# A change to a kernel

A Trainium2 kernel in raw Bass. Each change is traced through the code before it is run; then its result is given, and at the end why.

## The inputs

From the reference program:

~~~python
D_MODEL = 1024
BATCH = 1
SEQ = 256
DEPTH = 1
D_RNN = D_MODEL
N_LRU_BLOCKS = 16
LRU_BLOCK = D_RNN // N_LRU_BLOCKS
CONV_WIDTH = 4
LRU_C = 8.0
N_HEADS = 16
HEAD_DIM = 64
N_KV_GROUPS = 4
HEADS_PER_GROUP = N_HEADS // N_KV_GROUPS
D_ATTN = N_HEADS * HEAD_DIM
D_KV = N_KV_GROUPS * HEAD_DIM
CMP_LEN = 32
CMP_STRIDE = 16
CMP_HIDDEN = 256
SEL_LEN = 64
SEL_TOPK = 16
WINDOW = 512
Q_BLOCK = 64
FORCE_SCORE = 1e4
R_SEL = SEL_LEN // CMP_STRIDE
R_CMP = CMP_LEN // CMP_STRIDE
ALIBI_MAX_BIAS = 8.0
D_FF = 2816
D_PLE = 256
NORM_EPS = 1e-6
_IN_SIZES = (D_RNN, D_RNN, D_ATTN, D_KV, D_KV, D_KV, D_KV, D_KV, D_KV, 3 * N_HEADS, D_MODEL, D_MODEL)
D_IN = sum(_IN_SIZES)
IN_SPLITS = tuple(int(c) for c in np.cumsum(_IN_SIZES)[:-1])
DEPTH_2 = 2
N_A_LAYERS = DEPTH_2 // 2
N_B_LAYERS = DEPTH_2 - N_A_LAYERS
DN_ALPHA = (2.0 * DEPTH_2) ** 0.25
DN_BETA = (8.0 * DEPTH_2) ** -0.25
LN_EPS = 1e-5
HEAD_NORM_EPS = 1e-6
MIX_WIDTH = D_MODEL
MEM_LEN = 256
MEM_HEADS = 4
def setup_inputs(seed=0):
    out = dict(first_inputs(seed))
    for name, value in second_inputs(seed + 1).items():
        if name != "x":
            out[name + "_2"] = value
    return out
def setup_inputs(seed=0):
    import zlib
    import numpy as np
    out = dict(_drawn_inputs(seed))
    spreads = {}
    factors = {'lru_ba': 8.0,
     'lru_bx': 6.978,
     'cmp_pos_k': 24.531,
     'cmp_pos_v': 4.184,
     'ple_b_gate': 8.0,
     'a_b_gate_2': 8.0,
     'a_norm_g_2': 20.153}
    for name, (base, spread) in spreads.items():
        noise = np.random.default_rng([zlib.crc32(name.encode()), seed]).standard_normal(out[name].shape)
        drawn = base * np.exp(spread * noise) if base else spread * noise
        out[name] = jnp.asarray(drawn.astype(out[name].dtype))
    for name, factor in factors.items():
        out[name] = (out[name] * factor).astype(out[name].dtype)
    return out
~~~

## The kernel

This version passes the check below. Parts that the changes do not touch are left out, as marked.

~~~python
from contextlib import ExitStack
import numpy as np
import concourse.bass as bass
from concourse import mybir
F32 = mybir.dt.float32
U32 = mybir.dt.uint32
F32R = mybir.dt.float32r
ALU = mybir.AluOpType
ACT = mybir.ActivationFunctionType
AX = mybir.AxisListType.X
P = 128
D = 1024
S = 256
# ... lines 14 to 19 left out
HEADS, HD, GROUPS = 16, 64, 4
NCMP = 15
# ... lines 22 to 24 left out
GH, GDK, GDV = 4, 96, 192
# ... lines 26 to 32 left out
GBUF = 8
# ... lines 34 to 161 left out
def routing_parts():
    parts = []
    for g, slots in enumerate(((16, 18, 20), (29, 32, 35), (42, 46, 50)), 1):
        parts += [(slot, (part, 0, 0, TH * g)) for slot, part in zip(slots, ("keys", "pairs", "experts"))]
    for g in range(TURNS):
        parts += [(54 + 18 * g + 6 * i, (part, 0, 1, TH * g)) for i, part in enumerate(("keys", "pairs", "experts"))]
    for o in range(NT):
        b = P * (o + 1)
        for g, slots in enumerate(((98, 101, 104), (111, 115, 119), (125, 133, 138), (144, 149, 154))):
            parts += [(b + slot, (part, 1, o, TH * g)) for slot, part in zip(slots, ("keys", "pairs", "experts"))]
# ... lines 172 to 192 left out
def memory_rounds():
    rounds = []
    for kind, u in pipelined(len(MEM_UNITS)):
        if kind == "score" or u + (2 if kind == "turn" else 3) >= len(rounds):
# ... lines 197 to 207 left out
def job_plan():
    ids, drains, banks = {}, [], []
    state = {"bank": 0, "of": 8}
    def plan(stage, n, drain, fixed=None):
        for i in range(n):
            ids[(stage, i)] = len(drains)
            drains.append(drain)
            if fixed is None:
                banks.append(state["bank"])
                state["bank"] = (state["bank"] + 1) % state["of"]
            else:
                banks.append(fixed[i % len(fixed)])
    plan("xT_mix", 4, "dve")
    plan("xr", 4, "act")
    plan("kc", 1, "dve")
    plan("vc", 1, "dve")
    plan("k_sel", 1, "act")
    plan("k_win", 1, "act")
    plan("lru_r", 4, "act")
# ... lines 227 to 234 stand in the diff
    plan("cmp_score", 4, "dve")
    for kind, u in attention_order():
        for key in attention_jobs(kind, u):
            ids[key] = len(drains)
            drains.append("dve" if kind in ("score", "gate", "value") else "act")
# ... lines 240 to 255 left out
    def plan_steps(steps, prefix, suffix, per_score):
        for kind, u in steps:
            for i in range(per_score if kind == "score" else 1):
                ids[(f"{prefix}_{kind}{suffix}", 2 * u + i)] = len(drains)
                drains.append({"score": "dve", "turn": "act", "value": "dve"}[kind])
# ... lines 261 to 273 left out
    state.update(bank=0, of=4)
    plan_steps(pipelined(len(MEM_UNITS)), "mem", "0", 2)
    plan("gla_r", 4, "act", [4, 5, 6, 7])
    state.update(bank=0, of=8)
# ... lines 278 to 288 left out
    state.update(bank=0, of=2)
    attention = 0
    by_slot = pe_steps()
    for n in range(len(PASSES) * P + 1):
# ... lines 293 to 296 left out
        for name, what in by_slot.get(n, []):
# ... lines 298 to 315 left out
            if name[:4] in ("dil_", "mem_") and name[4:] in ("score", "turn", "value") and n >= P:
                o, u = what
                jobs = 1 if name[4:] != "score" else 2 if name[0] == "m" else o + 1
                for i in range(jobs):
                    plan(f"{name}1_{o}_{u}_{i}", 1, "act" if name[4:] == "turn" else "dve", [(2, 3, *beside)[attention % 4]])
# ... lines 321 to 329 left out
    before, last = [], {}
# ... lines 331 to 346 left out
def slots_of_rows(w):
    k, n = w.shape
    per = max(1, SLOT // n)
    out = []
    for c in range(0, k, per * P):
        blk = w[c:c + per * P]
        out.append(blk.reshape(-1, P, n).transpose(1, 0, 2).reshape(P, -1))
    return out
# ... lines 355 to 364 left out
def weight_slots(a):
# ... lines 366 to 371 left out
    mem_k = [slots_of_columns(a["w_mem_kv_2"][l][:, :256]) for l in range(2)]
    mem_v = [slots_of_rows(a["w_mem_kv_2"][l][:, 256:]) for l in range(2)]
    out += slots_of_columns(block_order(z["xr"]))
    out += slots_of_columns(z["kc"]) + slots_of_columns(z["vc"])
    out += slots_of_columns(z["ks"]) + slots_of_columns(z["kw"])
# ... lines 377 to 383 stand in the diff
        out += slots_of_columns(block_order(z[name]))[2 * i:2 * i + 2]
    out += slots_of_rows(block_order(a["w_out"][0], 0)) + mem_k[0]
    ffn_slot = len(out)
    gate = slots_of_columns(a["ffn_w_gate_up"][0][:, :FF])
    up = slots_of_columns(a["ffn_w_gate_up"][0][:, FF:])
    down = slots_of_rows(a["ffn_w_down"][0])
    out += [{"gate": gate, "up": up, "down": down}[kind][f] for kind, f in ffn_order()]
    out += mem_v[0]
    out += slots_of_rows(a["ple_w_gate"][0]) + slots_of_rows(a["ple_w_proj"][0])
# ... lines 393 to 395 left out
    out += slots_of_rows(np.concatenate([aw[:, :qk], aw[:, g0:g0 + 16], aw[:, qk:2 * qk]], 1))
    out += slots_of_columns(aw[:, g0 + 16:])
    out += [np.zeros((P, SLOT), np.float32)] * (len(out) % PAIR)
    out += slots_of_rows(aw[:, 2 * qk:2 * qk + vw]) + slots_of_rows(aw[:, 2 * qk + vw:g0])
    out += slots_of_rows(a["w_out_2"][0]) + slots_of_columns(a["peer_w_q_2"][0])
    out += mem_k[1] + mem_v[1]
    kv = a["shared_w_kv_2"]
    bw = a["b_w_in_2"][0]
    q = bw[:, :2304].reshape(D, 3, 6, 128).transpose(0, 2, 1, 3).reshape(D, 2304)
    v = kv[:, 768:].reshape(NK, P, 3, 256).transpose(0, 2, 1, 3).reshape(6, 4, P, 256)
    layer = slots_of_columns(kv[:, :768]) + list(v.transpose(0, 2, 1, 3).reshape(6, P, SLOT))
    layer += slots_of_columns(q)
    layer += slots_of_rows(a["w_out_2"][1])[:NK - 2] + slots_of_columns(a["peer_w_q_2"][1])
    out += layer * NT
    out += [np.zeros((P, SLOT), np.float32)] * (len(out) % PAIR)
    out += slots_of_columns(bw[:, 2304:]) + slots_of_rows(a["w_out_2"][1])[NK - 2:]
# ... lines 412 to 416 left out
def constant_columns(a):
# ... lines 418 to 426 left out
    put("ident", np.eye(P))
# ... lines 428 to 431 left out
    for name, key in (("conv_b", "conv_b"), ("lru_ba", "lru_ba"), ("lru_bx", "lru_bx"), ("lam", "lru_lambda")):
# ... lines 433 to 436 left out
    dc = t - (np.arange(NCMP) * 16 + 31)[None, None, :]
# ... lines 438 to 443 left out
    for n in "kv":
        put("pos_" + n, a[f"cmp_pos_{n}"][0].reshape(16, 2 * HD).T)
        put("w2_" + n, a[f"cmp_{n}_w2"][0].reshape(2, P, HD).transpose(1, 0, 2))
# ... lines 447 to 466 left out
def build(nc, x_in, memT_in, weights, consts, where, rows_in, peer_uv, out):
    ids, drains, banks, before, freed_count = job_plan()
# ... lines 469 to 472 left out
    with ctx:
# ... lines 474 to 476 left out
        def sem(name):
            if name not in named:
                named[name] = ctx.enter_context(nc.semaphore(name))
            return named[name]
# ... lines 481 to 483 left out
        ring = sb("weight_ring", [P, RING, SLOT])
# ... lines 485 to 502 left out
        def c(name, *dims):
            lo, hi = where[name]
            v = cst[:, lo:hi]
# ... lines 506 to 510 left out
        def area(lo, *dims):
            n = int(np.prod(dims))
            assert lo + n <= ARENA, (lo, dims)
            v = arena[:, lo:lo + n]
            if len(dims) == 2:
                v = v.rearrange("p (a b) -> p a b", a=dims[0])
            if len(dims) == 3:
                v = v.rearrange("p (a b c) -> p a b c", a=dims[0], b=dims[1])
            if len(dims) == 4:
                v = v.rearrange("p (a b c d) -> p a b c d", a=dims[0], b=dims[1], c=dims[2])
            return v
        ident = c("ident")
# ... lines 523 to 529 left out
        lru_t = area(8224, NK, S)
        gr = area(10272, NK, S)
        qT = area(12320, NK, S)
        kT = [area(14368, 2, S), area(14880, 2, S)]
        v_sw = area(15392, NT, 512)
        gmr = area(16416, NK, S)
# ... lines 536 to 549 stand in the diff
        cmp_s = area(small + 622, NT, HEADS, NCMP)
        stat = area(small + 1102, 128)
        lam_t = area(small + 1230, 10, NK)
        att_nm = area(small + 1310, 3, 2)
        att_sum = area(small + 1316, 3, 2)
        att_rec = area(small + 1322, 3, 2)
        cmp_st = area(small + 1328, NT, 4, HEADS)
        mem_nm, mem_sum, mem_rec = (area(small + 1328 + 6 * n, 3, 2) for n in range(3))
        assert small + 1328 + 128 <= ARENA
# ... lines 559 to 589 left out
        lo = 2 * D * GBUF
        sc = [area(lo + 2048 * t, 16, PN) for t in range(NT)]
        pq = [area(lo + 4096 + 512 * b, 2, S) for b in range(2)]
        rest = area(lo + 5120, 2 * TH * PN)
        onehot = area(lo + 5120, TH, PK, PK)
        top_v, top_i, top_f = (area(lo + 5632 + 64 * n, 2 * TH, PK) for n in range(3))
        best_v, best_j, pos_a, pos_b, sel_a, sel_b, pos_u = (area(lo + 5824 + 32 * n, TH, PK) for n in range(7))
        expert = [area(lo + 6048 + 128 * t, P) for t in range(NT)]
        gate_w = [area(lo + 6304 + 128 * t, PH, PK) for t in range(NT)]
        hdot = area(lo + 6560, P)
        peer_st = area(lo + 6688, 64)
        gate_sum = area(lo + 6752, TH)
        tile_qmT = area(lo + 6784, 2, P)
        assert lo + 7040 <= small + 1102
# ... lines 604 to 615 left out
        dil_E = [area(lo + 768 * b, 3, S) for b in range(3)]
        dil_E0 = [area(lo + 768 * b, 3, P) for b in range(3)]
        dil_PT = [area(lo + 2304 + 256 * b, 2, P) for b in range(2)]
        mem1_E = [area(lo + 2816 + 512 * b, 2, S) for b in range(2)]
        mem1_PT = [area(lo + 3840 + 512 * b, 4, P) for b in range(2)]
        mem1_diag = [area(lo + 4864 + 256 * b, 2, P) for b in range(2)]
        def wait_filled(e, key):
            e.wait_ge(sem("psum_filled"), ids[key] + 1)
        def wait_drained(e, key):
            n = ids[key]
            e.wait_ge(sem("drained_by_" + drains[n]), freed_count[n])
        def bank(key):
            return ps[banks[ids[key]]]
        def counter(e):
            count, pending = {}, {}
            def done(ins, name, n=1):
                ins.then_inc(sem(name), n)
                count[name] = count.get(name, 0) + n
                pending[name] = count[name]
                return ins
            def settle():
                for name, v in pending.items():
                    e.wait_ge(sem(name), v)
                pending.clear()
# ... lines 640 to 657 left out
        def _(pe):
            def next_weights():
                n = wt["n"]
                pe.wait_ge(sem(f"weights_loaded{n % RING // PAIR}"), 16 * (n // RING + 1))
                if n and not wt.pop("given", False):
                    wt["owed"] += 1
                wt["n"] = n + 1
                return ring[:, n % RING, :]
            def held_weights(i):
                n = wt["n"] + i
                pe.wait_ge(sem(f"weights_loaded{n % RING // PAIR}"), 16 * (n // RING + 1))
                return ring[:, n % RING, :]
# ... lines 670 to 672 left out
            def mm(o, lhsT, rhs, start, stop, end=False, turn=False):
                ins = pe.matmul(o, lhsT, rhs, start=start, stop=stop, is_transpose=turn or None)
                if end:
                    ins.then_inc(sem("psum_filled"), 1)
                elif wt["owed"]:
                    wt["owed"] -= 1
                    ins.then_inc(sem("weight_free"), 1)
            def begin(key):
                b = before[ids[key]]
                if b is not None:
                    pe.wait_ge(sem("drained_by_" + drains[b]), freed_count[b])
                return bank(key)
            def columns(stage_name, n, rhs, width=P, tokens=S):
                per = 512 // tokens
                for job in range(-(-n // per)):
                    b = begin((stage_name, job))
                    for i in range(per * job, min(n, per * job + per)):
                        w = next_weights()
                        at = (i % per) * tokens
                        for k in range(NK):
                            mm(b[0:width, at:at + tokens], w[:, k * width:(k + 1) * width], rhs[:, k, :], k == 0,
                               k == NK - 1, end=(k == NK - 1 and (i % per == per - 1 or i == n - 1)))
            def split_columns(key, m):
                slot = wt["n"]
                assert slot == Z_SLOT + m
                next_weights()
                pe.wait_ge(sem("z_low"), m + 1)
                b = begin(key)
                for k in range(NK):
                    cols = slice(k * P, (k + 1) * P)
# ... lines 703 to 706 left out
            def token_rows(stage_name, lhs, nk, n, parts, tiles=NT):
                bs = [begin((stage_name, i)) for i in range(tiles * len(parts))]
                per = max(1, SLOT // n)
                for k in range(nk):
                    if k % per == 0:
                        w = next_weights()
                    for t in range(tiles):
                        for h, (lo, width) in enumerate(parts):
                            at = (k % per) * n + lo
                            mm(bs[t * len(parts) + h][:, 0:width], lhs[:, k, t * P:(t + 1) * P], w[:, at:at + width],
                               k == 0, k == nk - 1, end=k == nk - 1)
            def turn_tokens(stage_name, src, ready, count):
                for i in range(4):
# ... lines 720 to 723 left out
                    for n in range(4):
                        k = 4 * (i % 2) + n
                        mm(b[:, n * P:(n + 1) * P], src[:, t, k * P:(k + 1) * P], ident, True, True, end=n == 3, turn=True)
            half = [(0, 512), (512, 512)]
            pe.sem_inc(sem("weight_free"), RING)
# ... lines 729 to 732 left out
            for n in "kv":
# ... lines 734 to 736 left out
            for stage_name in ("lru_r", "lru_i"):
                w = next_weights()
                if stage_name == "lru_r":
                    pe.wait_ge(sem("conv_done"), 1)
                for pair in range(4):
                    b = begin((stage_name, pair))
                    for i in range(2):
                        j = 2 * pair + i
                        mm(b[:, i * S:(i + 1) * S], w[:, j * P:(j + 1) * P], xc[:, j, :], True, True, end=i == 1)
            token_rows("v_sw", xT, NK, 512, [(0, 512)])
            w = next_weights()
            b = begin(("nsa_gate", 0))
            for t in range(NT):
# ... lines 750 to 783 stand in the diff
            for t in range(NT):
                bs = [begin(("cmp_score", 2 * t + s)) for s in range(2)]
                for j in range(NK):
                    for s in range(2):
                        mm(bs[s][:, j * NCMP:(j + 1) * NCMP], qT[s * HD:(s + 1) * HD, j, t * P:(t + 1) * P],
                           k_cmp[s * HD:(s + 1) * HD, j // 4, :], True, True, end=j == NK - 1)
            for kind, u in attention_order():
                if kind == "cmp":
                    for t in range(NT):
                        pe.wait_ge(sem("cmp_probs"), t + 1)
                        for q4 in range(4):
                            b = begin(("cmp_turn", t * 4 + q4))
                            for i in range(4):
                                mm(b[0:NCMP, i * P:(i + 1) * P], cmp_s[:, t, q4 * 4 + i, :], ident, True, True,
                                   end=i == 3, turn=True)
# ... lines 799 to 805 left out
                halves = [slice(s * HD, (s + 1) * HD) for s in range(2)]
                if kind == "score":
                    bs = [begin(("att_score", 2 * u + s)) for s in range(2)]
                    for br in range(2):
                        for s, h64 in enumerate(halves):
                            mm(bs[s][:, br * nk:(br + 1) * nk], qT[h64, j, t * P:(t + 1) * P], kT[br][h64, m, 0:nk],
                               True, True, end=br == 1)
                if kind == "turn":
# ... lines 814 to 816 left out
                    for n, (s, br, kb) in enumerate(blocks):
                        if n % 4 == 0:
                            b = begin(("att_turn", 2 * u + n // 4))
                        mm(b[:, n % 4 * P:(n % 4 + 1) * P], E[:, s, br, kb * P:(kb + 1) * P], ident, True, True,
                           end=n % 4 == 3, turn=True)
                if kind == "value":
# ... lines 823 to 827 left out
                    for s, h64 in enumerate(halves):
                        g = 2 * m + s
                        mm(b[h64, 0:P], v_cmp[0:NCMP, g * HD:(g + 1) * HD],
                           cmp_PT[0:NCMP, 2 * j + s, t * P:(t + 1) * P], True, False)
                    for br in range(2):
                        for kb in range(t + 1):
                            for s, h64 in enumerate(halves):
                                last = br == 1 and kb == t
                                at = br * 256 + (2 * m + s) * HD
                                mm(b[h64, 0:P], v_sw[:, kb, at:at + HD],
# ... lines 838 to 853 left out
            for n, (kind, f) in enumerate(ffn_order()):
                pe.wait_ge(sem("weight_free"), RING + first_slot + n + 1)
                w = w_split[n % SPLITS]
                if kind in ("gate", "up"):
                    b = begin(("ffn_" + kind, f))
                    for k in range(NK):
                        cols = slice(k * P, (k + 1) * P)
# ... lines 861 to 881 left out
            for l in range(1):
# ... lines 883 to 890 left out
                for t in range(NT):
                    mm(b[0:16, t * P:(t + 1) * P], qk_tok[:, t, GH * GDK:GH * GDK + 16], ident, True, True, end=t == 1,
                       turn=True)
# ... lines 894 to 932 left out
                def memory(kind, u):
# ... lines 934 to 939 left out
                    if kind == "turn":
                        b = begin(("mem_turn0", 2 * u))
                        pe.wait_ge(sem("mem_scaled"), u + 1)
                        for s in range(2):
                            for kb in range(2):
                                mm(b[:, (2 * s + kb) * P:(2 * s + kb + 1) * P], mem_E[u % 3][:, s, kb * P:(kb + 1) * P],
                                   ident, True, True, end=(s == 1 and kb == 1), turn=True)
                    if kind == "value":
                        b = begin(("mem_value0", 2 * u))
                        wait_drained(pe, ("mem_turn0", 2 * u))
                        for s in range(2):
                            h64 = slice(s * HD, (s + 1) * HD)
                            for kb in range(2):
                                at = (2 * m + s) * HD
# ... lines 954 to 957 left out
                bs = [begin(("gla_r", i)) for i in range(4)]
# ... lines 959 to 984 left out
            def turn_mix(t):
                pe.wait_ge(sem("mix_ready"), t + 1)
                for i, n in enumerate((4, 2)):
                    b = begin((f"gla_mixT_{t}", i))
                    for at in range(n):
                        k = 4 * i + at
                        mm(b[:, at * P:(at + 1) * P], mixin[:, t, k * P:(k + 1) * P], ident, True, True, end=at == n - 1,
                           turn=True)
# ... lines 993 to 1056 left out
            def add_slot(n):
# ... lines 1058 to 1065 left out
                if n % P == P - 1:
                    wait_freed(pe, n)
                    pe.sem_inc(sem("psum_filled"), 2)
# ... lines 1069 to 1074 left out
            def value_step(o, k):
                for i in range(3):
# ... lines 1077 to 1080 left out
                    key, at = (f"dil_v_{o}", i // 2), i % 2 * S
# ... lines 1082 to 1107 left out
            def dil_score(o, u):
                wait_drained(pe, (f"dil_q_{o}_{u}", 0))
                nk = (o + 1) * P
                for part in range(o + 1):
                    b = begin((f"dil_score1_{o}_{u}_{part}", 0))
                    gs = [0, 1, 2] if o == 0 else ([0, 1] if part == 0 else [2])
                    for g in gs:
                        at = (g - gs[0]) * nk
# ... lines 1116 to 1135 left out
            def mem_value(o, m):
                b = begin((f"mem_value1_{o}_{m}_0", 0))
                wait_drained(pe, (f"mem_turn1_{o}_{m}_0", 0))
                for s in range(2):
                    for kb in range(2):
                        at = (2 * m + s) * HD
# ... lines 1142 to 1233 left out
        def _(act):
            done, settle, count = counter(act)
            act.dma_start(cst[:, 0:n_early], consts[:, 0:n_early]).then_inc(sem("early_consts_loaded"), 16)
            def drain(key, pieces):
                wait_filled(act, key)
                for n, (o, i, f, kw) in enumerate(pieces):
                    last = n == len(pieces) - 1
                    done(act.activation(o, i, f, **kw), "drained_by_act" if last else "act_step")
# ... lines 1242 to 1263 left out
            def drain_mem_k(l):
                drain((f"mem_k{l}", 0), [(mem_k[:, l, :, :], two(bank((f"mem_k{l}", 0))[:, :]), ACT.Copy, {})])
            def drain_mem_v(l):
                for mt in range(2):
                    key = (f"mem_v{l}", mt)
                    drain(key, [(mem_v[:, l, mt, :], bank(key)[:, 0:256], ACT.Copy, {})])
# ... lines 1270 to 1272 left out
            def turned_tile(stage_name):
                for i in range(2):
                    key = (stage_name, i)
                    drain(key, [(tile_xT[:, 4 * i:4 * i + 4, :], bank(key)[:, :].rearrange("p (a s) -> p a s", a=4),
                                 ACT.Copy, {})])
            def high_part(m):
# ... lines 1279 to 1282 left out
                done(act.activation(z_high[:, m % SPLITS, :], ring[:, slot % RING, :], ACT.Copy,
                                    scale=HD ** -0.5 if m < NK else 1.0), "z_high")
            def half_copied(key, dst):
                wait_filled(act, key)
                done(act.activation(dst, bank(key)[:, S:2 * S], ACT.Copy), "z_half")
            def shape_gate(n):
# ... lines 1289 to 1293 left out
                elif i == 3:
                    v = (gr if name == "gr" else gmr).rearrange("p k s -> p (k s)")
                    done(act.activation(v, v, ACT.Gelu_apprx_tanh if name == "gr" else ACT.Sigmoid), "gates_shaped")
            def turned(stage_name):
                for i in range(4):
                    key = (stage_name, i)
                    drain(key, [(xT[:, 4 * (i % 2):4 * (i % 2) + 4, (i // 2) * P:(i // 2 + 1) * P],
                                 bank(key)[:, :].rearrange("p (a s) -> p a s", a=4), ACT.Copy, {})])
            act.wait_ge(sem("root_warm"), 1)
# ... lines 1303 to 1309 left out
            for i in range(4):
                act.wait_ge(sem("pad_zeroed"), 1)
                drain(("xr", i), [(xr_pad[:, 2 * i:2 * i + 2, 3:], two(bank(("xr", i))[:, :]), ACT.Copy, {})])
            for n, br in (("k_sel", 0), ("k_win", 1)):
                drain((n, 0), [(kT[br][:, :, :], two(bank((n, 0))[:, :]), ACT.Copy, {})])
            wait_drained(act, ("xT_mix", 3))
            act.wait_ge(sem("conv_done"), 1)
            for h in range(2):
                done(act.activation(x_low_high[:, 1, 4 * h:4 * h + 4, :], xT[:, 4 * h:4 * h + 4, :], ACT.Copy), "x_high_z")
            for name, dst, bias in (("lru_r", lru_a, "lru_ba"), ("lru_i", lru_i, "lru_bx")):
                for i in range(4):
                    b = bank((name, i))
                    drain((name, i), [(dst[:, 2 * i + h, :], b[:, h * S:(h + 1) * S], ACT.Sigmoid,
                                       dict(bias=c(bias)[:, 2 * i + h:2 * i + h + 1])) for h in range(2)])
            act.wait_ge(sem("lam_rate"), 1)
            settle()
            for j in range(NK):
                done(act.activation(lru_t[:, j, :], lru_a[:, j, :], ACT.Tanh, scale=lam_t[:, 8, j:j + 1]), "lru_tanh")
            settle()
            for j in range(NK):
                done(act.activation(lru_a[:, j, :], lru_a[:, j, :], ACT.Exp, scale=lam_t[:, 9, j:j + 1]), "lru_exp")
            for t in range(NT):
                drain(("v_sw", t), [(v_sw[:, t, :], bank(("v_sw", t))[:, :], ACT.Copy, {})])
            drain(("nsa_gate", 0), [(nsa_g.rearrange("p t b h -> p (t b h)"), bank(("nsa_gate", 0))[:, 0:96],
                                     ACT.Sigmoid, {})])
            act.wait_ge(sem("lru_b2"), 1)
            done(act.activation(lru_t.rearrange("p a s -> p (a s)"), lru_t.rearrange("p a s -> p (a s)"), ACT.Sqrt,
# ... lines 1337 to 1350 stand in the diff
                v = cmp_s[:, t].rearrange("p h c -> p (h c)")
                done(act.activation(v, v, ACT.Exp), "cmp_exp")
            unshaped = []
            for kind, u in attention_order():
                if kind == "score":
                    for n in unshaped:
# ... lines 1357 to 1369 left out
                if kind == "cmp":
                    act.wait_ge(sem("lru_scanned"), 1)
                    for i in range(8):
                        key = ("cmp_turn", i)
                        t, q4 = i // 4, i % 4
                        drain(key, [(cmp_PT[0:NCMP, q4 * 4:q4 * 4 + 4, t * P:(t + 1) * P],
                                     bank(key)[0:NCMP, :].rearrange("p (a s) -> p a s", a=4), ACT.Copy, {})])
                if kind == "turn":
                    for i in range(1 + UNITS[u][1]):
                        key = ("att_turn", 2 * u + i)
                        drain(key, [(att_PT[u % 2][:, 4 * i:4 * i + 4, :],
                                     bank(key)[:, :].rearrange("p (a s) -> p a s", a=4), ACT.Copy, {})])
# ... lines 1382 to 1391 left out
            def slot_high(n):
# ... lines 1393 to 1396 left out
                done(act.activation(w_split[n % SPLITS][:, 0, :], ring[:, slot % RING, :], ACT.Copy), "slot_high")
            slot_high(0)
            for i in range(4):
                wait_filled(act, ("xT_ffn", i))
                for k in range(4 * (i % 2), 4 * (i % 2) + 4):
                    done(act.activation(x_split[:, k, 0, (i // 2) * P:(i // 2 + 1) * P],
                                        bank(("xT_ffn", i))[:, k % 4 * P:(k % 4 + 1) * P], ACT.Copy,
# ... lines 1404 to 1406 left out
            for n, (kind, f) in enumerate(order):
# ... lines 1408 to 1415 left out
                done(act.activation(dst[f % 2], bank(("ffn_" + kind, f))[:, S:2 * S], ACT.Copy), "ffn_low")
# ... lines 1417 to 1431 left out
            for t in range(NT):
                for h, (lo, n) in enumerate(((0, GH * GDK + 16), (GH * GDK + 16, GH * GDK))):
                    key = ("gla_qk", 2 * t + h)
                    drain(key, [(qk_tok[:, t, lo:lo + n], bank(key)[:, 0:n], ACT.Copy, {})])
            drain(("qm0", 0), [(qmT[:, :, :], two(bank(("qm0", 0))[:, :]), ACT.Copy, dict(scale=HD ** -0.5))])
            drain(("gla_g1", 0), [(g1T[0:16, :], bank(("gla_g1", 0))[0:16, 0:S], ACT.Copy, {})])
            for name, dst, scale in (("gla_q", gq, GDK ** -0.5), ("gla_k", gk, 1.0)):
                for t in range(NT):
                    drain((name, t), [(dst[0:GDK, :, t * P:(t + 1) * P],
# ... lines 1441 to 1451 left out
            for i in range(4):
                t, h = i // 2, i % 2
                drain(("gla_v", i), [(gv[:, t, h * 384:(h + 1) * 384], bank(("gla_v", i))[:, 0:384], ACT.Copy, {})])
            for kind, u in pipelined(len(MEM_UNITS)):
# ... lines 1456 to 1460 left out
                if kind == "turn":
                    drain(key, [(mem_PT[u % 2][:, :, :], bank(key)[:, :].rearrange("p (a s) -> p a s", a=4),
                                 ACT.Copy, {})])
            for i in range(4):
                t, h = i // 2, i % 2
                drain(("gla_r", i), [(grs[:, t, h * 384:(h + 1) * 384], bank(("gla_r", i))[:, 0:384], ACT.Silu, {})])
# ... lines 1467 to 1475 left out
            for t in range(NT):
                for i, n in enumerate((4, 2)):
                    key = (f"gla_mixT_{t}", i)
                    drain(key, [(mixT[:, 4 * i:4 * i + n, t * P:(t + 1) * P],
                                 bank(key)[:, 0:n * P].rearrange("p (a s) -> p a s", a=n), ACT.Copy, {})])
            def turned_peer_tile(t):
                for i in range(2):
                    key = (f"xT_peer0_{t}", i)
                    drain(key, [(xT[:, 4 * i:4 * i + 4, t * P:(t + 1) * P],
                                 bank(key)[:, :].rearrange("p (a s) -> p a s", a=4), ACT.Copy, {})])
            def head_tile(h, t):
                key = (f"peer_q0_{h}_{t}", 0)
                drain(key, [(pq[h][:, :, t * P:(t + 1) * P], bank(key)[:, 0:2 * P].rearrange("p (a s) -> p a s", a=2),
                             ACT.Copy, {})])
            def head_tile_keys(h, t):
                key = (f"peer_s0_{h}_{t}", 0)
                drain(key, [(sc[t][:, 2 * h:2 * h + 2, :], bank(key)[:, 0:2 * P].rearrange("p (a s) -> p a s", a=2),
                             ACT.Copy, {})])
            def head(h):
                key = (f"peer_q0_{h}", 0)
                drain(key, [(pq[h % 2], two(bank(key)[:, :]), ACT.Copy, {})])
            def head_keys(h):
                key = (f"peer_s0_{h}", 0)
                drain(key, [(sc[t][:, 2 * h:2 * h + 2, :],
# ... lines 1500 to 1524 left out
            def blocks(key, dst, n, width=P, **kw):
                drain(key, [(dst, bank(key)[:, 0:n * width].rearrange("p (a s) -> p a s", a=n), ACT.Copy, kw)])
# ... lines 1527 to 1540 left out
            for n in range(SLOTS + 2 * LATER):
                for name, what in ACT_STEPS.get(n, []):
# ... lines 1543 to 1566 left out
                    if name == "dil_v":
                        o, = what
                        for h in range(2):
                            key = (f"dil_v_{o}", h)
                            size = S if h else 512
                            drain(key, [(dv[:, o, h * 512:h * 512 + size], bank(key)[:, 0:size], ACT.Copy, {})])
# ... lines 1573 to 1604 left out
        def _(pool):
# ... lines 1606 to 1631 left out
            for n in range(SLOTS):
# ... lines 1633 to 1637 left out
                pool.sem_inc(sem("gather_turn"), 1)
# ... lines 1639 to 1642 left out
        def _(dve):
            done, settle, count = counter(dve)
# ... lines 1645 to 1676 left out
            def post_norm(stage_name, first, g, name):
# ... lines 1678 to 1691 left out
                dve.sem_inc(sem("rows_used"), 1)
            def statistics(t):
                at = 12 * t
# ... lines 1695 to 1698 left out
            def layer_norm(n, t, g, b, name):
# ... lines 1700 to 1706 left out
                if t == NT - 1:
                    dve.sem_inc(sem("rows_used"), 2)
# ... lines 1709 to 1744 left out
            def experts(l, t, h, size):
# ... lines 1746 to 1749 left out
                for q, (pos, sel) in enumerate(((pos_a, sel_a), (pos_b, sel_b))):
                    op, val = (ALU.logical_shift_right, 4) if q == 0 else (ALU.bitwise_and, 15)
                    pos, sel, at = pos[:, 0:size], sel[:, 0:size], pos_u[:, 0:size].bitcast(U32)
                    step(dve.tensor_scalar(at, best_j[:, 0:size].bitcast(U32), val, None, op))
                    step(dve.tensor_copy(pos, at))
# ... lines 1755 to 1775 left out
            def add_to_x(stage_name, t):
                for h in range(2):
                    key = (stage_name, h)
                    wait_filled(dve, key)
                    cols = slice(h * 512, (h + 1) * 512)
                    done(dve.scalar_tensor_tensor(x[:, t, cols], x[:, t, cols], ALPHA, bank(key)[:, :], ALU.mult,
                                                  ALU.add), "drained_by_dve")
                settle()
                statistics(t)
            def dil_soft(o, u):
# ... lines 1786 to 1788 left out
                for part in range(o + 1):
                    key = (f"dil_score1_{o}_{u}_{part}", 0)
                    wait_filled(dve, key)
                    lo, n = (0, 3) if o == 0 else ((0, 2) if part == 0 else (2, 1))
                    done(dve.scalar_tensor_tensor(
                        E[:, lo:lo + n, :], bank(key)[:, 0:n * nk].rearrange("p (g k) -> p g k", g=n),
                        P ** -0.5, mask[:, lo:lo + n, :], ALU.mult, ALU.add), "drained_by_dve")
                settle()
                row_max(E.rearrange("p g k -> p (g k)"), att_nm[:, u % 3, 0:1], "dil_max")
            def dil_normaliser(o, u):
# ... lines 1799 to 1801 left out
                step(dve.tensor_scalar(dil_diag[u % 3], ident, r, None, ALU.mult), "dil_diag")
            def mem_soft(o, m):
# ... lines 1804 to 1807 left out
                settle()
                row_max(mem1_E[m], mem_nm[:, m, :], "mem_max")
            def mem1_normaliser(o, m):
                dve.wait_ge(sem("mem_exp"), len(MEM_UNITS) + 2 * o + m + 1)
                r = mem_rec[:, m, :]
                step(dve.reciprocal(r, mem_sum[:, m, :]))
                for s in range(2):
                    step(dve.tensor_scalar(mem1_diag[m][:, s, :], ident, r[:, s:s + 1], None, ALU.mult),
                         "mem_diag" if s else "dve_step")
            def mixed(key, k):
# ... lines 1818 to 1823 stand in the diff
            lam = c("lam")
            step(dve.tensor_scalar(lam_t[:, 4, :], lam, -1.0, None, ALU.mult))
            step(dve.tensor_tensor(lam_t[:, 0, :], lam, lam_t[:, 4, :], ALU.max), "lam_abs")
            dve.wait_ge(sem("lam_exp"), 1)
            step(dve.tensor_scalar(lam_t[:, 2, :], lam_t[:, 1, :], 1.0, None, ALU.add), "lam_w")
            step(dve.tensor_scalar(lam_t[:, 5, :], lam_t[:, 2, :], -1.0, None, ALU.add))
# ... lines 1830 to 1842 left out
            for k in range(4):
                for j in range(NK):
                    src = xr_pad[:, j, k:k + S]
                    if k == 0:
                        done(dve.tensor_scalar(xc[:, j, :], src, cw[:, k, j:j + 1], c("conv_b")[:, j:j + 1],
                                               ALU.mult, ALU.add), "dve_step")
                    else:
                        done(dve.scalar_tensor_tensor(xc[:, j, :], src, cw[:, k, j:j + 1], xc[:, j, :], ALU.mult,
                                                      ALU.add), "dve_step")
                settle()
            dve.sem_inc(sem("conv_done"), 1)
            dve.wait_ge(sem("consts_loaded"), 16)
            for n in "kv":
                key = (n + "c", 0)
                wait_filled(dve, key)
                for g in range(GROUPS):
                    for par in range(2):
                        ch = slice(par * HD, (par + 1) * HD)
                        src = bank(key)[(g % 2) * HD:(g % 2 + 1) * HD, (g // 2) * S + par:(g // 2 + 1) * S:2]\
                            .rearrange("p (c l) -> p c l", l=8)
# ... lines 1863 to 1869 stand in the diff
            done(dve.tensor_tensor(x_low_high[:, 0], xT[:, :, :], x_low_high[:, 1], ALU.subtract), "x_low")
            flat = [v.rearrange("p a s -> p (a s)") for v in (lru_t, lru_i, xc, lru_a)]
            wait_drained(dve, ("lru_i", 3))
            step(dve.tensor_tensor(flat[1], flat[1], flat[2], ALU.mult))
            dve.wait_ge(sem("lru_tanh"), NK)
            step(dve.tensor_scalar(flat[2], flat[0], 1.0, None, ALU.add))
# ... lines 1876 to 1885 left out
            settle()
            dve.sem_inc(sem("lru_scanned"), 1)
# ... lines 1888 to 1893 left out
            step(dve.tensor_copy(k_cmp[:, :, :].rearrange("p m c -> p (m c)"), bank(("k_cmp", 0))[:, 0:2 * NCMP]),
                 "drained_by_dve")
            wait_filled(dve, ("v_cmp", 0))
            step(dve.tensor_copy(v_cmp[0:NCMP, :], bank(("v_cmp", 0))[0:NCMP, 0:256]), "drained_by_dve")
# ... lines 1898 to 1900 left out
            bias = c("cmp_bias", NT * NK, 2, NCMP)
            mask = c("cmp_mask", NT, NCMP)
            full = [P, HEADS, NCMP]
            for t in range(NT):
                s, st = cmp_s[:, t], cmp_st[:, t]
                for h in range(2):
                    key = ("cmp_score", 2 * t + h)
                    wait_filled(dve, key)
                    done(dve.tensor_tensor(s.rearrange("p (j h) c -> p h j c", h=2)[:, h],
                                           bank(key)[:, 0:NK * NCMP].rearrange("p (j c) -> p j c", j=NK),
                                           bias[:, t * NK:(t + 1) * NK, h, :], ALU.add), "drained_by_dve")
                settle()
# ... lines 1913 to 1934 left out
            def add_recurrence(u):
                js = {13: slice(0, 4), 14: slice(4, 7), 15: slice(7, 8)}.get(u)
                if js:
                    settle()
# ... lines 1939 to 2016 left out
            for i in range(4):
# ... lines 2018 to 2022 left out
                dve.sem_inc(sem("ple_biased"), 1)
            dve.sem_inc(sem("rows_used"), 1)
# ... lines 2025 to 2032 left out
            K = slice(0, GDK)
# ... lines 2034 to 2062 left out
            dve.sem_inc(sem("gla_decayed"), 1)
# ... lines 2064 to 2073 left out
            for n in range(NCH - 1):
                for hp in range(2):
                    key = ("gla_kv", 2 * n + hp)
                    wait_filled(dve, key)
                    for i in range(2):
                        h = 2 * hp + i
                        cols = slice(h * GDV, (h + 1) * GDV)
                        src = bank(key)[K, i * GDV:(i + 1) * GDV]
# ... lines 2082 to 2088 left out
                dve.sem_inc(sem("gla_state"), 1)
# ... lines 2090 to 2118 left out
            dve.sem_inc(sem("rows_used"), 1)
            for i in range(4):
# ... lines 2121 to 2129 left out
                if hp:
                    settle()
                    dve.sem_inc(sem("mix_ready"), 1)
# ... lines 2133 to 2174 left out
def prepare(inputs):
    a = {k: np.asarray(v) for k, v in inputs.items()}
    cols = constant_columns(a)
    where, at = {}, 0
# ... lines 2179 to 2203 left out
~~~

## The check

Each version is built for the chip and then run in the instruction-level simulator with its race detector on. The run must end, and the outputs must be finite and agree with the reference within bounds. A version can fail by a data race, a semaphore race, a deadlock, NaN or inf, wrong values, a read of memory that it has not written, or a refusal by the build. The simulator fills memory that was never written with NaN and refuses most reads of bytes that still belong to an earlier tile.

## Change 1, to the kernel above

~~~diff
--- before.py
+++ after.py
@@ -227,8 +227,8 @@
     plan("lru_i", 4, "act")
     plan("v_sw", 2, "act")
     plan("nsa_gate", 1, "act")
-    plan("hid_k", 2, "act")
-    plan("hid_v", 2, "act")
+    plan("hid", 1, "act")
+    plan("hid_turn", 1, "act")
     plan("q", NK, "dve")
     plan("k_cmp", 1, "dve")
     plan("v_cmp", 1, "dve")
@@ -377,7 +377,7 @@
     out += [block_diagonal(a["lru_wa"][0]), block_diagonal(a["lru_wx"][0])]
     out += slots_of_rows(np.concatenate([z["vs"], z["vw"]], 1))
     out += slots_of_columns(z["g"].reshape(D, 16, 3)[:, BLOCKS].transpose(0, 2, 1).reshape(D, 48), 48)
-    out += slots_of_rows(a["cmp_k_w1"][0]) + slots_of_rows(a["cmp_v_w1"][0])
+    out += [s for pair in zip(slots_of_rows(a["cmp_k_w1"][0]), slots_of_rows(a["cmp_v_w1"][0])) for s in pair]
     z_slot = len(out)
     out += slots_of_columns(block_order(z["q"]))
     for name, i in GATES:
@@ -536,14 +536,19 @@
         gma = area(18464, NK, S)
         yT = area(20512, NK, S)
         xn = area(20512, NT, D)
-        cmp_in = {n: [area(20512 + 1024 * (n == "v") + 512 * h, GROUPS, P) for h in range(2)] for n in "kv"}
+        cmp_in = {n: [area(20512 + 1024 * (n == "v") + 512 * h, 8, GROUPS, 16) for h in range(2)] for n in "kv"}
+        def cmp_at(n, h, l):
+            lo = 20512 + 1024 * (n == "v") + 512 * h + HD * l + h
+            return area(lo, HD)
         att_E = [area(24016 + 1024 * b, 2, 2, S) for b in range(3)]
         att_E0 = [area(24016 + 1024 * b, 2, 2, P) for b in range(3)]
         att_PT = [area(4128 + 1024 * b, 8, P) for b in range(2)]
         pair_nm, pair_sum, pair_rec = (area(27088 + 12 * n, 3, 4) for n in range(3))
         cmp_PT = area(6176, HEADS, S)
         small = 22560
-        hidT = {n: area(small + 120 * (n == "v"), 2, 4 * NCMP) for n in "kv"}
+        hid = area(27136, 2, P)
+        hidT_both = area(27392, 2, P)
+        hidT = {n: hidT_both[:, :, HD * (n == "v"):HD * (n == "v") + HD] for n in "kv"}
         k_cmp = area(small + 240, 2, NCMP)
         v_cmp = area(small + 270, 256)
         nsa_g = area(small + 526, NT, 3, HEADS)
@@ -750,34 +755,37 @@
                 for k in range(NK):
                     mm(b[:, t * 48:(t + 1) * 48], xT[:, k, t * P:(t + 1) * P], w[:, k * 48:(k + 1) * 48],
                        k == 0, k == NK - 1, end=(t == 1 and k == NK - 1))
+            b = begin(("hid", 0))
             for n in "kv":
-                bs = [begin(("hid_" + n, h)) for h in range(2)]
                 wait_drained(pe, (n + "c", 0))
-                for lp in range(16):
-                    if lp % 4 == 0:
-                        w = next_weights()
-                    src = cmp_in[n][lp // 8].rearrange("p g (c l) -> p g c l", l=8)
-                    rhs = src[:, :, lp // 8:lp // 8 + NCMP, lp % 8]
-                    for h in range(2):
-                        at = (lp % 4) * 256 + h * P
-                        mm(bs[h][:, 0:4 * NCMP].rearrange("p (g c) -> p g c", g=4), w[:, at:at + P], rhs,
-                           lp == 0, lp == 15, end=lp == 15)
+            for lp in range(16):
+                if lp % 4 == 0:
+                    ws = {n: next_weights() for n in "kv"}
+                for n in "kv":
+                    at = HD * (n == "v")
+                    mm(b[at:at + HD, 0:256], cmp_at(n, lp // 8, lp % 8),
+                       ws[n][:, (lp % 4) * 256:(lp % 4 + 1) * 256], lp == 0, lp == 15, end=lp == 15 and n == "v")
             pe.wait_ge(sem("x_low"), 1)
             for j in range(NK):
                 split_columns(("q", j), j)
+                if j == 1:
+                    pe.wait_ge(sem("hid_shaped"), 2)
+                    b = begin(("hid_turn", 0))
+                    for h in range(2):
+                        mm(b[:, h * P:(h + 1) * P], hid[:, h, :], ident, True, True, end=h == 1, turn=True)
             give_back()
             pe.wait_ge(sem("consts_loaded"), 16)
-            wait_drained(pe, ("hid_v", 1))
+            wait_drained(pe, ("hid_turn", 0))
             b = begin(("k_cmp", 0))
             for s in range(2):
                 for h in range(2):
-                    rhs = hidT["k"][:, h, :].rearrange("p (m s c) -> p s m c", m=2, s=2)[:, s]
+                    rhs = hidT["k"][:, h, :].rearrange("p (m s c) -> p s m c", m=2, s=2)[:, s, :, 0:NCMP]
                     mm(b[s * HD:(s + 1) * HD, 0:2 * NCMP].rearrange("p (m c) -> p m c", m=2), c("w2_k", 2, HD)[:, h, :],
                        rhs, h == 0, h == 1, end=(s == 1 and h == 1))
             b = begin(("v_cmp", 0))
             for g in range(GROUPS):
                 for h in range(2):
-                    mm(b[0:NCMP, g * HD:(g + 1) * HD], hidT["v"][:, h, g * NCMP:(g + 1) * NCMP],
+                    mm(b[0:NCMP, g * HD:(g + 1) * HD], hidT["v"][:, h, 16 * g:16 * g + NCMP],
                        c("w2_v", 2, HD)[:, h, :], h == 0, h == 1, end=(g == 3 and h == 1))
             wait_drained(pe, ("k_cmp", 0))
             wait_drained(pe, ("q", NK - 1))
@@ -1337,14 +1345,20 @@
                                 scale=2.0), "lru_root")
             high_part(0)
             high_part(1)
-            for n in "kv":
-                for h in range(2):
-                    key = ("hid_" + n, h)
-                    drain(key, [(hidT[n][:, h, :], bank(key)[:, 0:4 * NCMP], ACT.Gelu_apprx_tanh, {})])
+            wait_filled(act, ("hid", 0))
+            for n in range(2):
+                at = slice(HD * n, HD * n + HD)
+                done(act.activation(hid[at].rearrange("p a n -> p (a n)"), bank(("hid", 0))[at, 0:256], ACT.Gelu_apprx_tanh),
+                     "hid_shaped")
+            settle()
+            act.sem_inc(sem("drained_by_act"), 1)
             high_part(2)
             for j in range(NK):
                 high_part(j + 3)
                 half_copied(("q", j), qT[:, j, :])
+                if j == 1:
+                    drain(("hid_turn", 0), [(hidT_both[:, :, :], bank(("hid_turn", 0))[:, 0:2 * P]
+                                             .rearrange("p (a s) -> p a s", a=2), ACT.Copy, {})])
             high_part(NK + 3)
             for t in range(NT):
                 act.wait_ge(sem("cmp_shifted"), t + 1)
@@ -1818,6 +1832,7 @@
                 wait_filled(dve, key)
                 done(dve.tensor_copy(tile_mixT[:, k, :], bank(key)[:, 0:P]), "drained_by_dve")
             done(dve.memset(stat[:, 126:127], 1.0), "root_warm")
+            done(dve.memset(area(22560, 1), 0.0), "root_warm")
             normalised_x(0)
             turned("xT_mix", "g_mix")
             done(dve.memset(xr_pad[:, :, 0:3], 0.0), "pad_zeroed")
@@ -1863,7 +1878,7 @@
                         for h in range(2):
                             pos = c("pos_" + n)[ch, h * 8:(h + 1) * 8].unsqueeze(1).to_broadcast([HD, 16, 8])
                             last = g == GROUPS - 1 and par == 1 and h == 1
-                            done(dve.tensor_tensor(cmp_in[n][h][ch, g, :].rearrange("p (c l) -> p c l", l=8), src,
+                            done(dve.tensor_tensor(cmp_in[n][h][ch, :, g, :].rearrange("p l c -> p c l"), src,
                                                    pos, ALU.add), "drained_by_dve" if last else "dve_step")
                 settle()
             dve.wait_ge(sem("x_high_z"), 2)
~~~

### Trace

**Step 1. The hunks.**
- `job_plan`: the four jobs of `hid_k`/`hid_v` become `hid` and `hid_turn`, one bank each, both drained by ACT and both planned before `q`.
- `weight_slots`: the w1 slots of k and v now alternate.
- Areas: `cmp_in` becomes [l, g, c]; `cmp_at` gives 64 contiguous columns. `hid` takes 27136..27392 and `hidT_both` 27392..27648; `hidT` are views of it.
- PE: the hidden layer has tokens as the stationary operand, k on partitions 0..63 and v on 64..127. A transpose follows `q` job 1, and `k_cmp`/`v_cmp` use a group pitch of 16.
- ACT: two Gelu halves on `hid_shaped`, a bare `sem_inc` of `drained_by_act`, and a drain of `hid_turn` inside the q loop.
- DVE: a memset of column 22560 on `root_warm`; the `cmp_in` write is permuted.

**Step 2. Does the new indexing give the same numbers?** The write puts (l, g, c) at 64l+16g+c. `cmp_at(n, h, l)` starts at 64l+h, so column 16g+c reads (l, g, c+h), which is what the old `lp // 8:lp // 8 + NCMP` gave for c below 15. Column c=15 with h=1 is a spill that nothing consumes: `[:, s, :, 0:NCMP]` and `16 * g:16 * g + NCMP` drop it. The last spill, h=1 and l=7, reads base+1024. For k that is `cmp_in["v"][0]` element 0, written because both `wait_drained(pe, (n + "c", 0))` come first. For v it is 20512+2048=22560, which the new memset writes. The DVE settles that memset before its later `kc`/`vc` drains, so the read is of written bytes. `xn` ends at 22560 and does not cover it.

**Step 3. Are the matmul operands and the PSUM groups legal?** lhsT is [128, 64], rhs is [128, 256], and the output is [64, 256] at partition 0 or 64: 1 KiB of one bank. The k and v groups are open together, but they lie in quadrants 0-1 and 2-3. The Trainium skill's PSUM page says that `first_mm` clears bits per bank and written quadrant, so neither clears the other. Only the last v matmul signals, and TensorE matmuls finish in program order. This closes.

**Step 4. Do the fill numbers agree with the issue order?** Let `hid` have id H. Then `hid_turn` is H+1, `q0` H+2 and `q1` H+3. PE raises `psum_filled` for hid (H+1), q0 (H+2), q1 (H+3), hid_turn (H+4). ACT's `half_copied(("q", 0))` waits for H+3, which is q1's fill, so it is merely late. `half_copied(("q", 1))` waits for H+4, the transpose's fill. The `hid_turn` drain alone would wait for only H+2, but it stands behind that H+4 wait, so it is ordered. PE needs `hid_shaped` at 2 for the transpose, and ACT raises it before the q loop. For PE to reach q1, `z_low` must reach 2. ACT has issued `high_part(0)` and `high_part(1)` by then; the DVE lines that make `z_low` are left out. No cycle shows in the printed lines. From q2 (id H+4, wait H+5) the counts match again.

**Step 5. Is the early `root_warm` wait spoiled?** ACT waits for 1 and DVE now raises it twice, in one queue; the first increment, the `stat` memset, is the one that meets the wait. The bytes ACT needs are still ordered.

**Step 6. When does a ring slot become free?** `next_weights` does `wt["owed"] += 1`, and `mm` pays one owed unit per matmul: `ins.then_inc(sem("weight_free"), 1)`. Calling it for slot n therefore declares slot n-1 finished, and the next matmul announces it. In the old loop one slot was in use at a time, so this was true. The new line `ws = {n: next_weights() for n in "kv"}` calls it twice and then uses both slots for four values of `lp`.

Slot numbers: xr 8 (0..7), kc 2, vc 2, ks 2, kw 2 (to 15), two block diagonals (16, 17), vs/vw at 512 wide with two row blocks per slot 4 (18..21), gate 1 (22). The first w1 slot is 23, with four slots each for k and v: 23..30.

First trip, lp=0: the call for 23 owes slot 22, the call for 24 owes slot 23. The k matmul of lp=0 pays the first. The v matmul of lp=0 pays the second, so `weight_free` reaches RING+24, saying that 0..23 are free. Slot 23 is `ws["k"]`, still to be read by the k matmuls of lp=1, 2 and 3.

Middle trip, lp=4: calls for 25 and 26 owe 24 and 25. Slot 25 is announced free by the v matmul of lp=4, but is read at lp=5..7. Last trip, lp=12: slot 29 is announced at lp=12 and read until lp=15.

**Step 7. Does loading in pairs hide it?** Loads share a semaphore by `n % RING // PAIR`, and the padding `len(out) % PAIR` zero slots makes an even length for PAIR 2. With pairs (22, 23), (24, 25), ... the early slot is the second, closing member of its pair. At RING+24 both 22 and 23 count as free, so the pair is refilled. Had w1 begun on an even slot, the partner would have held the refill back. It begins on 23, so it does not. A load of one slot at a time would be exposed too.

The loader's own waits are left out. The initial `pe.sem_inc(sem("weight_free"), RING)` and the later `wait_ge(sem("weight_free"), RING + first_slot + n + 1)` show that the count means slots released, so the refill of slot 23 is gated by RING+24. Nothing else orders that DMA write after the lp=1..3 reads of `ring[:, 23 % RING, :]`. TensorE's completion order covers only matmuls up to the one that incremented.

**Step 8. Does the bare increment on ACT disturb anything?** `act.sem_inc(sem("drained_by_act"), 1)` follows `settle()`, so the release of the bank is sound and matches the plan's one count. But it bypasses `done`, so `count["drained_by_act"]` runs one below the semaphore from there on. Every later ACT `settle()` with a drain pending waits for a `drained_by_act` value one too low. Whether such a settle guards a read on ACT cannot be told from the printed lines; this is a second, weaker suspicion.

**Step 9. Space.** `hidT_both` ends at 27648; `area` asserts against ARENA, whose value is left out. `pair_rec` ends at 27124, so no printed attention buffer overlaps. Whether a left-out area does is not shown.

**Step 10. Weighing.** The arithmetic of the hidden layer, the transpose and the fill order hold. The fault met first is the early release of slots 23, 25, 27 and 29. It follows from the code on every schedule as an unordered refill against PE reads, whatever the timing, provided the loader trusts `weight_free` as the count implies. The forecast is that the race detector reports a data race on the weight ring.

Verdict before the run: it fails with a data race (chance of passing: 17 in 100).

### Result

The version failed with a data race.

~~~text
RaceCondition: Single-core race (core 0)
WRITE(weight_ring) without proper synchronization with prior op READ(weight_ring) which is PE instruction #195, but this WRITE is only synchronized with PE instructions through #194. The current op is SDMA packets on HWDGE queue of SP (qSPDynamicHW) engines 0,1,2,3,4,5,6,7,8,9,10,11,12,13,14,15 (#17 on engine 0).
Prior Instruction I-295 :  PE Matmult out=[dt.float32@bank7_set:[[512, 64], [1, 256]]] in=[dt.float32@weight_ring_set+7424:[[8192, 128], [1, 256]], dt.float32@arena_set+20576:[[28752, 128], [1, 64]]] start_tensor_calc=False stop_tensor_calc=False tile_size=(128, 64) tile_position=(0, 0) 
Current Instruction I-6306 :  SP DMACopy out=[dt.float32@weight_ring_set+6144:[[8192, 128], [1, 2048]], R64[SP_bcreg0_lo:SP_bcreg0_hi]] in=[dt.float32@weights_set:R[SP_tmp_6304][[2048, 128], [1, 2048]], R64[SP_bcreg0_lo:SP_bcreg0_hi]] queue=qSPDynamicHW mode=Copy oob_is_err=True cce_op=AluOpType.bypass single_packet=False ant_dge_precooked=True  update:S[weights_loaded3]+=16
~~~

## Trying a fix

Steps 6 and 7 found it: SP's pair refill at +6144 covers ring slots 6 and 7; PE #195, k at lp=1, reads 7168+256, slot 23; ordering reaches #194. Repair: release k's slot only after its fourth read. Step 8's uncounted drain is mended too.

~~~diff
--- before.py
+++ after.py
@@ -761,6 +761,8 @@
             for lp in range(16):
                 if lp % 4 == 0:
-                    ws = {n: next_weights() for n in "kv"}
+                    ws = {"k": next_weights(), "v": held_weights(0)}
                 for n in "kv":
+                    if n == "v" and lp % 4 == 3:
+                        next_weights()
                     at = HD * (n == "v")
                     mm(b[at:at + HD, 0:256], cmp_at(n, lp // 8, lp % 8),
@@ -1353,4 +1355,5 @@
             settle()
             act.sem_inc(sem("drained_by_act"), 1)
+            count["drained_by_act"] += 1
             high_part(2)
             for j in range(NK):
~~~

The v matmul of lp=3, 7 and 11 now announces the k slot after its last read; the next k matmul announces the v slot. Slot 29 stays owed past the ending matmul, so q0 must pay two units, and the q weights refill later, but the slots wanted before that are already free. Z_SLOT numbering is unchanged. The main remaining risks are the fill order around hid_turn and overlaps with areas in left-out lines; a pass is more likely than not. Chance of passing: 72 in 100.

The patched version passed the check.

The pass confirms the release order in the patched loop: it cures the fault and keeps the change. It was not run on a chip. That the slots wanted before q0 are already free was a guess at left-out loader lines, which the pass fits. The added `count["drained_by_act"] += 1` agrees with `done`, but no run tested it alone, so its need is not proven.

## Why change 1 failed

The rule is in `next_weights` and `mm`: each fetch without the `given` flag owes the release of the previous slot, and a later matmul that is not an ending one pays it. The matmul that pays this unit must be the last read of that slot or come after it, unless the slot's partner in the pair still holds the refill back. Before the change one slot was held at a time.

A chip has the same hazard: the Trainium skill's page "Trainium Architecture — The Big Picture" says that engines synchronize only through semaphores. Whether bytes change depends on timing.

The trace in hindsight. The forecast of the trace was right; steps 6 and 7 decided it. Step 7 rested on left-out loader waits and on a conditional PAIR value; the message settles both. Step 9 left ARENA open: the arena row of 28752 in the message exceeds 27648. The pass shows that the check accepts the fill order of step 4 and the double `root_warm` of step 5. The patched version also corrects the count of step 8; whether a later ACT `settle()` needed that is not shown.

To carry over. When a loop that held one ring slot at a time is changed to hold two, check what each fetch call releases, and count the release against the last read of the older slot.
